# A change to a kernel

A Trainium2 kernel in Tile for eight cores. Each change is traced through the code before it is run; then its result is given, and at the end why.

## The reference

~~~python
import jax, jax.numpy as jnp
from jax import lax
import numpy as np
D_MODEL = 1024
BATCH = 1
SEQ = 1024
DEPTH = 1
CHUNK = 64
D_MIX = D_MODEL
D_HGRN = D_MIX // 2
D_CONV = D_MIX - D_HGRN
HGRN_HEAD_DIM = 128
HGRN_HEADS = D_HGRN // HGRN_HEAD_DIM
CONV_WIDTH = 3
CONV_GROUPS = 8
EPS = 1e-6
IN_COLS = 4 * D_HGRN + 4 * D_CONV
kernel_name = "hgrn2_shortconv_parallel_hybrid"
def rmsnorm(x, g):
    xf = x.astype(jnp.float32)
    y = xf * lax.rsqrt(jnp.mean(xf * xf, axis=-1, keepdims=True) + EPS)
    return (y * g.astype(jnp.float32)).astype(x.dtype)
def grouped_rmsnorm(x, g, n_groups):
    bsz, s, w = x.shape
    xf = x.astype(jnp.float32).reshape(bsz, s, n_groups, w // n_groups)
    y = xf * lax.rsqrt(jnp.mean(xf * xf, axis=-1, keepdims=True) + EPS)
    return (y.reshape(bsz, s, w) * g.astype(jnp.float32)).astype(x.dtype)
def hgrn2_chunkwise(q, log_f, k, v):
    bsz, s, h, dk = q.shape
    dv = v.shape[-1]
    nc = s // CHUNK
    def split(t):
        return t.reshape(bsz, nc, CHUNK, h, t.shape[-1]).transpose(0, 3, 1, 2, 4)
    q, log_f, k, v = (split(t).astype(jnp.float32) for t in (q, log_f, k, v))
    b = jnp.cumsum(log_f, axis=3)
    g = b[..., -1:, :]
    q_dec = q * jnp.exp(b)
    k_inv = k * jnp.exp(-b)
    k_end = k * jnp.exp(g - b)
    causal = jnp.tril(jnp.ones((CHUNK, CHUNK), dtype=bool))
    scores = jnp.einsum('bhnck,bhnsk->bhncs', q_dec, k_inv)
    scores = jnp.where(causal, scores, 0.0)
    o_intra = jnp.einsum('bhncs,bhnsv->bhncv', scores, v)
    chunk_update = jnp.einsum('bhnsk,bhnsv->bhnkv', k_end, v)
    chunk_decay = jnp.exp(g[..., 0, :])
    def step(state, inp):
        dec, upd = inp
        return dec[..., None] * state + upd, state
    s0 = jnp.zeros((bsz, h, dk, dv), jnp.float32)
    _, s_before = lax.scan(step, s0, (jnp.moveaxis(chunk_decay, 2, 0),
                                      jnp.moveaxis(chunk_update, 2, 0)))
    s_before = jnp.moveaxis(s_before, 0, 2)
    o_inter = jnp.einsum('bhnck,bhnkv->bhncv', q_dec, s_before)
    o = o_intra + o_inter
    return o.transpose(0, 2, 3, 1, 4).reshape(bsz, s, h, dv)
def causal_depthwise_conv(u, w):
    c = u.shape[-1]
    return lax.conv_general_dilated(
        u, w.astype(u.dtype)[:, None, :], window_strides=(1,),
        padding=[(CONV_WIDTH - 1, 0)],
        dimension_numbers=('NWC', 'WIO', 'NWC'), feature_group_count=c)
def setup_float32(seed: int = 0) -> dict:
    key = jax.random.key(0)
    ks = jax.random.split(key, 9)
    f32 = jnp.float32
    x = jax.random.normal(ks[0], (BATCH, SEQ, D_MODEL), f32)
    norm_gain = 1.0 + 0.02 * jax.random.normal(ks[1], (DEPTH, D_MODEL), f32)
    w_in = jax.random.normal(ks[2], (DEPTH, D_MODEL, IN_COLS), f32) * D_MODEL ** -0.5
    lb_logits = 1.0 + 0.1 * jax.random.normal(ks[3], (DEPTH + 1, D_HGRN), f32)
    conv_w = jax.random.normal(ks[4], (DEPTH, CONV_WIDTH, D_CONV), f32) * CONV_WIDTH ** -0.5
    hgrn_norm_gain = 1.0 + 0.02 * jax.random.normal(ks[5], (DEPTH, D_HGRN), f32)
    conv_norm_gain = 1.0 + 0.02 * jax.random.normal(ks[6], (DEPTH, D_CONV), f32)
    w_out = jax.random.normal(ks[7], (DEPTH, D_MIX, D_MODEL), f32) * D_MIX ** -0.5
    final_norm_gain = 1.0 + 0.02 * jax.random.normal(ks[8], (D_MODEL,), f32)
    return {"x": x, "norm_gain": norm_gain, "w_in": w_in, "lb_logits": lb_logits,
            "conv_w": conv_w, "hgrn_norm_gain": hgrn_norm_gain,
            "conv_norm_gain": conv_norm_gain, "w_out": w_out,
            "final_norm_gain": final_norm_gain}
def reference_float32(x, norm_gain, w_in, lb_logits, conv_w, hgrn_norm_gain,
              conv_norm_gain, w_out, final_norm_gain):
    bsz, s, _ = x.shape
    lower_bounds = jnp.cumsum(jax.nn.softmax(lb_logits.astype(jnp.float32), axis=0), axis=0)
    splits = [D_HGRN, 2 * D_HGRN, 3 * D_HGRN, 4 * D_HGRN,
              4 * D_HGRN + D_CONV, 4 * D_HGRN + 2 * D_CONV, 4 * D_HGRN + 3 * D_CONV]
    for l in range(DEPTH):
        h = rmsnorm(x, norm_gain[l])
        proj = jnp.einsum('bsd,dc->bsc', h, w_in[l])
        q, f_logit, i_in, z_a, u, gate_b, gate_c, z_b = jnp.split(proj, splits, axis=-1)
        lb = lower_bounds[l]
        f = lb + (1.0 - lb) * jax.nn.sigmoid(f_logit.astype(jnp.float32))
        log_f = jnp.log(f)
        k = 1.0 - f
        hs = (bsz, s, HGRN_HEADS, HGRN_HEAD_DIM)
        o_a = hgrn2_chunkwise(q.reshape(hs), log_f.reshape(hs), k.reshape(hs), i_in.reshape(hs))
        o_a = grouped_rmsnorm(o_a.reshape(bsz, s, D_HGRN).astype(x.dtype),
                              hgrn_norm_gain[l], HGRN_HEADS)
        o_a = o_a * jax.nn.silu(z_a)
        y_b = gate_b * causal_depthwise_conv(gate_c * u, conv_w[l])
        o_b = grouped_rmsnorm(y_b, conv_norm_gain[l], CONV_GROUPS) * jax.nn.silu(z_b)
        mixed = jnp.concatenate([o_a, o_b], axis=-1)
        x = x + jnp.einsum('bsc,cd->bsd', mixed, w_out[l])
    return rmsnorm(x, final_norm_gain)
_drawn_inputs = setup_float32
def setup_float32(seed=0):
    import zlib
    import numpy as np
    out = dict(_drawn_inputs(seed))
    spreads = {}
    factors = {}
    for name, (base, spread) in spreads.items():
        noise = np.random.default_rng([zlib.crc32(name.encode()), seed]).standard_normal(out[name].shape)
        drawn = base * np.exp(spread * noise) if base else spread * noise
        out[name] = __import__('jax').numpy.asarray(drawn.astype(out[name].dtype))
    for name, factor in factors.items():
        out[name] = (out[name] * factor).astype(out[name].dtype)
    return out
def setup_inputs():
    return {k: jnp.asarray(v).astype(jnp.bfloat16) for k, v in setup_float32(0).items()}
def reference(**inputs):
    out = reference_float32(**{k: v.astype(jnp.float32) for k, v in inputs.items()})
    return jax.tree.map(lambda v: v.astype(jnp.bfloat16), out)
~~~

## The kernel

This version passes the check below.

~~~python
import ml_dtypes
import numpy as np
import concourse.bass as bass
import concourse.tile as tile
from concourse import masks
from concourse import mybir
from concourse.kernels.custom_comms.operand import DstId, remote_transfer
from concourse.libnrt import (
    TRN2_NUM_CORES_PER_NODE,
    PhysicalAddress,
    get_dma_mask_from_physical,
    logical_to_physical_core_id,
)
NODE = TRN2_NUM_CORES_PER_NODE
FP = mybir.dt.float32
BF = mybir.dt.bfloat16
ACT = mybir.ActivationFunctionType
ALU = mybir.AluOpType
P = 128
T = 512
EPS = 1e-6
def input_shard_spec():
    pair = "hbm"
    return {
        "x": (None, ("core_a", "core_b"), None),
        "lb_logits": (None, pair),
        "conv_w": (None, None, pair),
        "hgrn_norm_gain": (None, pair),
        "conv_norm_gain": (None, pair),
    }
def _peer(node, lg, rank):
    src = logical_to_physical_core_id(lg, node, trn_type="TRN2")
    dst = logical_to_physical_core_id(lg - lg % 8 + rank, node, trn_type="TRN2")
    pa = PhysicalAddress.from_phys(dst)
    return DstId(rid=pa.rid, pnc=pa.pnc), get_dma_mask_from_physical(src, dst)
def _pick(mask, taken, n):
    free = [e for e in range(16) if (mask & ~taken) >> e & 1][:n]
    assert len(free) == n
    return sum(1 << e for e in free)
def kernel(tc: tile.TileContext, ins: dict, outs: list) -> None:
    nc = tc.nc
    x = ins["x"][0]
    w_in = ins["w_in"][0]
    w_out = ins["w_out"][0]
    out = outs[0][0]
    s = np.arange(P)
    tri = (s[:, None] % 64 <= s[None, :64]).astype(np.float32)
    blk = (s[:, None] // 64 == s[None, :] // 64).astype(np.float32) / 64.0
    ctab = nc.inline_tensor(np.concatenate([tri, blk], axis=1).astype(ml_dtypes.bfloat16), name="ctab")
    with (
        tc.sbuf_pool(name="sb", bufs=1) as sb,
        tc.psum_pool(name="ps", bufs=8) as ps,
    ):
        def bank(shape, dt=FP, name="bank"):
            return ps.tile(shape, dt, name=name, tag="bank")
        E = mybir.EngineType
        ms = tc.manual_schedule(engines={E.Activation, E.PE, E.DVE, E.Pool})
        ms.__enter__()
        nc.scalar.preload_act_table_set("silu_and_others")
        flat = lambda ap: ap.rearrange("p a c -> p (a c)")
        xt = []
        h_t = nc.tensor.partition_id() % 2
        xt = [sb.tile([P, 1024], BF, name=f"x{m}") for m in range(2)]
        nc.sync.dma_start(out=xt[0][:], in_=x[0:P, :])
        rows_g = sb.tile([8, P], BF, name="rows_g")
        NR = 14
        rows = sb.tile([NR, P], BF, name="rows")
        cst = sb.tile([P, 320], BF, name="cst")
        warm = sb.tile([P, T], BF, name="warm")
        nc.vector.memset(warm[:], 0.0)
        nc.scalar.dma_start(out=rows_g[:], in_=ins["norm_gain"][0].rearrange("(r c) -> r c", c=P))
        nc.scalar.dma_start(out=xt[1][:], in_=x[P : 2 * P, :])
        masks.make_identity(nc, cst[:, 0:P])
        nc.scalar.dma_start(out=rows[0:4, :], in_=ins["lb_logits"].rearrange("l (i c) -> (l i) c", c=P))
        nc.gpsimd.dma_start(out=rows[4:6, :], in_=ins["hgrn_norm_gain"].rearrange("l (i c) -> (l i) c", c=P))
        nc.gpsimd.dma_start(out=rows[6:8, :], in_=ins["conv_norm_gain"].rearrange("l (i c) -> (l i) c", c=P))
        nc.gpsimd.dma_start(out=rows[8:14, :], in_=ins["conv_w"][0].rearrange("j (i c) -> (j i) c", c=P))
        ident = cst[:, 0:128]
        tri2 = cst[:, 128:192]
        blkones = cst[:, 192:320]
        pid = nc.sync.partition_id()
        h_s = pid % 2
        col = dict(q=0, f=1, i=2, za=3, u=4, b=5, c=6, zb=7)
        w_v = w_in.rearrange("(k p) c -> p k c", p=P)
        W = {g: sb.tile([P, 8, 256], BF, name=f"w_{g}") for g in col}
        def load_w(g):
            for ks in (slice(0, 4), slice(4, 8)) if g == "f" else (slice(0, 8),):
                nc.sync.dma_start(out=W[g][:, ks, :], in_=w_v[:, ks, bass.ds(h_s * 256 + col[g] * 512, 256)])
        for g in ("f", "i", "q", "u", "c", "b", "zb", "za"):
            load_w(g)
            if g == "i":
                nc.sync.dma_start(out=cst[:, P:], in_=ctab[:, :])
        wo = sb.tile([P, 8, 1024], BF, name="wo")
        def load_wo(which):
            for n in which:
                row = ((h_s * 2 + n % 4) % 4) * P + n // 4 * 512
                nc.sync.dma_start(out=wo[:, n, :], in_=w_out[bass.ds(row, P), :])
        PK = 132
        pk_w = sb.tile([P, PK], FP, name="pk")
        s_in_w = sb.tile([P, 3, PK], FP, name="s_in")
        pk = pk_w[:].bitcast(BF)
        s_in = s_in_w[:].bitcast(BF)
        mix_in = [sb.tile([P, 2, P], BF, name=f"mix_in{i}") for i in range(2)]
        rb = sb.tile([P, 8, 1024], BF, name="rb")
        nhalf = sb.tile([P, 1], FP, name="nhalf")
        nc.gpsimd.memset(nhalf[:], -0.5)
        nc.gpsimd.memset(s_in_w[:], 0.0)
        coll = tc.collective(
            replica_groups=[list(range(8))],
            shared_outs=[s_in_w[:], mix_in[0][:], mix_in[1][:], rb[:]],
            sems=13,
        )
        cc = coll.__enter__()
        sem_s = cc.sems[0]
        sem_m = cc.sems[1:3]
        sem_o = [None] + list(cc.sems[3:10])
        sem_h = [None] + list(cc.sems[10:13])
        def arms():
            for arm in tc.SwitchCoreId([mybir.EngineType.Pool], n=4 * NODE):
                yield arm.node_id_4 & 1, arm.logical, arm.logical % 8
        ones = sb.tile([P, P], BF, name="ones")
        nc.vector.memset(ones[:], 1.0 / P)
        unit = sb.tile([P, P], BF, name="unit")
        nc.vector.memset(unit[:], 1.0)
        epst = sb.tile([P, 1], FP, name="epst")
        nc.vector.memset(epst[:], EPS)
        reset = sb.tile([P, 2, P], BF, name="reset")
        nc.vector.memset(reset[:], 1.0)
        nc.vector.memset(reset[:, :, 0:1], 0.0)
        sc = sb.tile([P, 4, P], BF, name="sc")
        nc.vector.memset(sc[:], 0.0)
        par_g = sb.tile([P, 8], FP, name="par_g")
        par = sb.tile([P, NR], FP, name="par")
        gain_a = lambda i: par[:, 4 + i : 5 + i]
        gain_b = lambda i: par[:, 6 + i : 7 + i]
        cw = lambda j, i: par[:, 8 + 2 * j + i : 9 + 2 * j + i]
        lbd = sb.tile([P, 5, 2], FP, name="lbd")
        fa = lambda i: lbd[:, 2, i : i + 1]
        fb = lambda i: lbd[:, 3, i : i + 1]
        nfb = lambda i: lbd[:, 4, i : i + 1]
        hT = sb.tile([P, 8, 256], BF, name="hT")
        ss = sb.tile([P, 4], FP, name="ss")
        rs = sb.tile([P, 2], FP, name="rs")
        diag = [sb.tile([P, P], BF, name=f"diag{m}") for m in range(2)]
        junk = [sb.tile([P, 1024], BF, name=f"junk{m}") for m in range(2)]
        wb = bank([P, T])
        for _ in range(3):
            nc.tensor.matmul(wb[:], warm[:, 0:P], warm[:], start=True, stop=True)
        def stat(m, cut):
            nc.scalar.activation(
                junk[m][:, 0:cut], xt[m][:, 0:cut], ACT.Square, scale=1.0 / 32, accum_out=ss[:, m : m + 1])
            if cut < 1024:
                nc.vector.scalar_tensor_tensor(
                    junk[m][:, cut:], xt[m][:, cut:], 1.0 / 1024, xt[m][:, cut:], ALU.mult, ALU.mult,
                    accum_out=ss[:, m + 2 : m + 3])
        def root(m, cut):
            c = ss[:, m : m + 1]
            if cut < 1024:
                nc.vector.tensor_scalar(c, c, ss[:, m + 2 : m + 3], EPS, ALU.add, ALU.add)
            else:
                nc.gpsimd.tensor_tensor(c, c, epst[:], ALU.add)
            nc.gpsimd.tensor_tensor(rs[:, m : m + 1], c, nhalf[:], ALU.pow)
        pp = bank([P, 8], BF)
        def trans(m):
            for k in range(8):
                if m == 0 and k == 4:
                    nc.tensor.transpose(pp[:, 0:8], rows_g[:], cst[0:8, 0:8])
                nc.tensor.matmul(
                    tp[2 * m + k // 4][:, k % 4, :], xt[m][:, k * P : (k + 1) * P], ident, start=True, stop=True)
        def evac_dve(m, k, n):
            nc.vector.tensor_tensor(
                hT[:, k : k + n, m * P : (m + 1) * P], tp[2 * m + k // 4][:, k % 4 : k % 4 + n, :],
                par_g[:, k : k + n].unsqueeze(2).to_broadcast([P, n, P]), ALU.mult)
        def evac_act(m, k):
            nc.scalar.activation(
                hT[:, k, m * P : (m + 1) * P], tp[2 * m + k // 4][:, k % 4, :], ACT.Copy, scale=par_g[:, k : k + 1])
        th = sb.tile([P, T], FP, name="th")
        lf = sb.tile([P, T], FP, name="lf")
        kk = sb.tile([P, T], FP, name="kk")
        b = sb.tile([P, 4, P], FP, name="b")
        be = sb.tile([P, 4, P], FP, name="be")
        enb = sb.tile([P, T], FP, name="enb")
        eb = sb.tile([P, 4, P], FP, name="eb")
        kinv = sb.tile([P, T], BF, name="kinv")
        rsb = sb.tile([P, 256], BF, name="rsb")
        tp = [bank([P, 4, P]) for _ in range(4)]
        pp2 = bank([P, NR], BF)
        CUT = 640
        stat(0, CUT)
        trans(0)
        root(0, CUT)
        nc.vector.tensor_copy(par_g[:], pp[:, 0:8])
        evac_dve(0, 0, 4)
        stat(1, 1024)
        trans(1)
        evac_dve(0, 4, 4)
        root(1, 1024)
        for k in (6, 7):
            evac_act(1, k)
        evac_dve(1, 0, 4)
        evac_dve(1, 4, 2)
        for m in range(2):
            nc.scalar.activation(diag[m][:], ident, ACT.Copy, scale=rs[:, m : m + 1])
        def raw(k):
            return hT[:, k, :]
        def full(k):
            return hn[:, k, :]
        def proj(acc, g, i, rhs, ks=range(8)):
            for k in ks:
                nc.tensor.matmul(acc, W[g][:, k, i * P : (i + 1) * P], rhs(k), start=(k == 0), stop=(k == 7))
        rs_ps = bank([P, 256])
        f_ps = [bank([P, 256]) for _ in range(2)]
        def f_part(m, i, ks=(0, 1, 2, 3, 6, 4, 5, 7)):
            t_ = slice(m * P, (m + 1) * P)
            for k in ks:
                nc.tensor.matmul(
                    f_ps[i][:, t_], W["f"][:, k, i * P : (i + 1) * P], hT[:, k, t_], start=(k == 0), stop=(k == 7))
        for ks in (range(4), range(4, 8)):
            for i in range(2):
                f_part(0, i, ks)
        f_part(1, 0)
        for m in range(2):
            nc.tensor.matmul(rs_ps[:, m * P : (m + 1) * P], unit[:], diag[m][:], start=True, stop=True)
        nc.tensor.transpose(pp2[:], rows[:], cst[0:NR, 0:NR])
        nc.vector.tensor_copy(par[:], pp2[:])
        nc.vector.tensor_sub(lbd[:, 0, :], par[:, 0:2], par[:, 2:4])
        f_part(1, 1)
        nc.scalar.copy(rsb[:], rs_ps[:])
        nc.scalar.activation(lbd[:, 1, :], lbd[:, 0, :], ACT.Tanh, scale=0.5)
        v_ps = bank([P, 2, 256])
        for m in range(2):
            for k in range(8):
                nc.tensor.matmul(v_ps[:, m, :], hT[:, k, m * P : (m + 1) * P], W["i"][:, k, :], start=(k == 0), stop=(k == 7))
        for i in range(2):
            sl = slice(i * 256, (i + 1) * 256)
            nc.vector.tensor_tensor(th[:, sl], f_ps[i][:], rsb[:], ALU.mult)
            nc.scalar.activation(th[:, sl], th[:, sl], ACT.Tanh, scale=0.5)
            if i == 0:
                nc.vector.tensor_scalar(lbd[:, 2, :], lbd[:, 1, :], 0.25, 0.75, ALU.mult, ALU.add)
                nc.vector.tensor_scalar(lbd[:, 3, :], lbd[:, 1, :], -0.25, 0.25, ALU.mult, ALU.add)
                nc.vector.tensor_scalar(lbd[:, 4, :], lbd[:, 1, :], 0.25, -0.25, ALU.mult, ALU.add)
        xr = sb.tile([P, 1024], BF, name="xr")
        fg = sb.tile([P, 1024], BF, name="fg")
        hn = sb.tile([P, 8, 256], BF, name="hn")
        zero = sb.tile([P, 1], FP, name="zero")
        nc.gpsimd.memset(zero[:], 0.0)
        nc.gpsimd.memset(pk_w[:], 0.0)
        rs2 = sb.tile([P, 256], BF, name="rs2")
        nc.gpsimd.tensor_tensor(rs2[:], rsb[:], rsb[:], ALU.mult)
        for k in range(8):
            nc.gpsimd.tensor_tensor(hn[:, k, :], hT[:, k, :], rsb[:], ALU.mult)
        over_heads = lambda row: row.unsqueeze(1).to_broadcast([P, 2, 256])
        heads = lambda ap: ap.rearrange("p (i t) -> p i t", i=2)
        nc.scalar.preload_act_table_set("natural_log_exp_and_others")
        halves = [(slice(i * 256, (i + 1) * 256), slice(2 * i, 2 * i + 2)) for i in range(2)]
        for i, (sl, s2) in enumerate(halves):
            nc.scalar.activation(lf[:, sl], th[:, sl], ACT.Ln, bias=fa(i), scale=fb(i))
            nc.vector.tensor_scalar(kk[:, sl], th[:, sl], nfb(i), fb(i), ALU.mult, ALU.add)
        dcw = sb.tile([P, 6, P], BF, name="dcw")
        for j in range(3):
            for i in range(2):
                nc.vector.tensor_scalar(dcw[:, 2 * j + i, :], ident, cw(j, i), None, ALU.mult)
        v = sb.tile([P, 2, 256], BF, name="v")
        def save_v(m):
            nc.scalar.activation(v[:, m, :], v_ps[:, m, :], ACT.Copy, scale=rs[:, m : m + 1])
        q_ps = bank([P, 2, 256])
        for i in range(2):
            proj(q_ps[:, i, :], "q", i, raw)
        for sl, s2 in halves:
            nc.vector.tensor_tensor_scan(flat(b[:, s2, :]), flat(reset[:]), lf[:, sl], 0.0, ALU.mult, ALU.add)
            nc.vector.tensor_tensor(be[:, s2, :], b[:, s2, :], b[:, s2, 63:64].to_broadcast([P, 2, P]), ALU.subtract)
        for i, (sl, s2) in enumerate(halves):
            save_v(i)
            nc.scalar.activation(enb[:, sl], flat(be[:, s2, :]), ACT.Exp, scale=-1.0)
            nc.vector.tensor_mul(kinv[:, sl], kk[:, sl], enb[:, sl])
        nc.scalar.activation(flat(eb[:]), flat(be[:]), ACT.Exp)
        e63 = sb.tile([P, 4], FP, name="e63")
        nc.scalar.activation(e63[:], b[:, :, 63], ACT.Exp)
        u_p = bank([P, 2, 256])
        for i in range(2):
            proj(u_p[:, i, :], "u", i, raw)
        c_p = bank([P, 2, 256])
        proj(c_p[:, 0, :], "c", 0, raw, range(2))
        kT_ps = bank([P, 4, P], BF)
        for n in range(4):
            nc.tensor.transpose(kT_ps[:, n, :], kinv[:, n * P : (n + 1) * P], ident)
        proj(c_p[:, 0, :], "c", 0, raw, range(2, 8))
        proj(c_p[:, 1, :], "c", 1, raw, range(1))
        kT = sb.tile([P, 4, P], BF, name="kT")
        nc.scalar.copy(kT[:], kT_ps[:])
        us = sb.tile([P, 2, 256], BF, name="us")
        ebr = sb.tile([P, 2, 256], FP, name="ebr")
        nc.gpsimd.tensor_tensor(ebr[:], heads(flat(eb[:])), over_heads(rsb[:]), ALU.mult)
        G = sb.tile([P, 2], FP, name="G")
        nc.vector.tensor_mul(G[:], eb[:, 0::2, 127], e63[:, 1::2])
        GE = sb.tile([P, 2], FP, name="GE")
        nc.gpsimd.tensor_tensor(GE[:], G[:], eb[:, 1::2, 127], ALU.mult)
        nc.vector.tensor_tensor(us[:], u_p[:], over_heads(rs2[:]), ALU.mult)
        up = bank([P, 4, P])
        for n in range(4):
            nc.tensor.matmul(up[:, n, :], kT[:, n, :], v[:, n % 2, n // 2 * P : (n // 2 + 1) * P], start=True, stop=True)
        proj(c_p[:, 1, :], "c", 1, raw, range(1, 8))
        ue = sb.tile([P, 2, P], FP, name="ue")
        X = sb.tile([P, 2, P], BF, name="X")
        nc.vector.tensor_tensor(ue[:], up[:, 1::2, :], eb[:, 1::2, 127:128].to_broadcast([P, 2, P]), ALU.mult)
        pf = sb.tile([P, 4], FP, name="pf")
        nc.gpsimd.tensor_copy(pf[:, 0::2], e63[:, 0::2])
        nc.gpsimd.tensor_tensor(pf[:, 1::2], e63[:, 0::2], G[:], ALU.mult)
        nc.gpsimd.tensor_tensor(pk_w[:, 130:132], pf[:, 1::2], eb[:, 1::2, 127], ALU.mult)
        for i in range(2):
            nc.vector.scalar_tensor_tensor(
                pk[:, i * P : (i + 1) * P], up[:, 2 * i, :], GE[:, i : i + 1], ue[:, i, :], ALU.mult, ALU.add)
        nc.vector.tensor_mul(pk[:, 256:260].rearrange("p (i c) -> p i c", i=2), c_p[:, :, 254:], us[:, :, 254:])
        for i in range(2):
            nc.scalar.activation(X[:, i, :], up[:, 2 * i, :], ACT.Copy, scale=G[:, i : i + 1])
        qd = sb.tile([P, 4, P], BF, name="qd")
        nc.vector.tensor_mul(heads(flat(qd[:])), q_ps[:], ebr[:])
        for node, lg, r in arms():
            tr, taken = [], 0
            for d in (1, 2, 3):
                dst, mask = _peer(node, lg, (r + 2 * d) % 8)
                mk = _pick(mask, taken, 4)
                taken |= mk
                tr.append(remote_transfer(
                    dst_ids=[dst], dma_engine_mask=mk, remote_sem=sem_s.sem,
                    src=pk_w[:] if r + 2 * d < 8 else zero[:], dst=s_in_w[:, d - 1, :] if r + 2 * d < 8 else s_in_w[:, d - 1, 0:1]))
            cc.remote_dma_fused(tr)
        nc.gpsimd.memset(xr[:, 0:1], 0.0)
        nc.sync.dma_start(out=xr[:], in_=x[bass.ds(h_s * P, P), :])
        load_wo([4, 5, 0, 1])
        nc.sync.dma_start(out=fg[:], in_=ins["final_norm_gain"][None, :].to_broadcast([P, 1024]))
        load_wo([6, 7, 2, 3])
        cc.wait_inc(sem_s, 12, acquire=[s_in_w[:]])
        b_p = bank([P, 2, 256])
        proj(b_p[:, 0, :], "b", 0, full)
        proj(b_p[:, 1, :], "b", 1, full, range(2))
        sd_ps = bank([P, 4, 64])
        sf_ps = bank([64, 4, 64])
        for n in range(4):
            lo, hi = kinv[:, n * P : n * P + 64], kinv[:, n * P + 64 : (n + 1) * P]
            nc.tensor.matmul(sd_ps[0:64, n, :], lo, qd[:, n, 0:64], start=True, stop=True)
            nc.tensor.matmul(sd_ps[64:128, n, :], hi, qd[:, n, 64:], start=True, stop=True)
            nc.tensor.matmul(sf_ps[:, n, :], lo, qd[:, n, 64:], start=True, stop=True)
        nc.scalar.copy(sc[0:64, :, 64:], sf_ps[:])
        qf = sb.tile([P, 4, P], BF, name="qf")
        nc.gpsimd.tensor_tensor(qf[:], qd[:], pf[:].unsqueeze(2).to_broadcast([P, 4, P]), ALU.mult)
        cu = sb.tile([P, 2, 258], BF, name="cu")
        nc.vector.tensor_mul(cu[:, :, 2:], c_p[:], us[:])
        for lo in (0, 64):
            part = slice(lo, lo + 64)
            nc.vector.tensor_tensor(
                sc[part, :, part], sd_ps[part], tri2[part].unsqueeze(1).to_broadcast([64, 4, 64]), ALU.mult)
        nc.vector.tensor_copy(cu[:, :, 0:2], s_in[:, 0, 256:260].rearrange("p (i c) -> p i c", i=2))
        sums = [sb.tile([P, 2, P], BF, name=f"sums{j}") for j in range(2)]
        for j in range(2):
            for i in range(2):
                c = slice(i * P, (i + 1) * P)
                nc.vector.scalar_tensor_tensor(
                    sums[j][:, i, :], sums[0][:, i, :] if j else s_in[:, 2, c],
                    s_in_w[:, 1 - j, 130 + i : 131 + i], s_in[:, 1 - j, c],
                    ALU.mult, ALU.add)
        t_b = bank([P, 12])
        t_p = [t_b[:, 0:4].rearrange("p (a c) -> p a c", c=1), t_b[:, 4:12].rearrange("p (a c) -> p a c", c=2)]
        y_ps = bank([P, 2, 256])
        zb_p = [bank([P, 256]) for _ in range(2)]
        o_ps = bank([P, T])
        r_b = bank([P, 4, P])
        za_p = bank([P, 2, 256])
        r_p = [bank([P, 4, P]), r_b]
        proj(b_p[:, 1, :], "b", 1, full, range(2, 8))
        bs = sb.tile([P, 2, 256], FP, name="bs")
        nc.scalar.copy(bs[:], b_p[:])
        proj(zb_p[0][:], "zb", 0, full, range(2))
        for i in range(2):
            for j in range(3):
                nc.tensor.matmul(y_ps[:, i, :], dcw[:, 2 * j + i, :], cu[:, i, j : j + 256], start=(j == 0), stop=(j == 2))
        yb = sb.tile([P, T], BF, name="yb")
        nc.vector.tensor_mul(heads(yb[:]), y_ps[:], bs[:])
        sq_b = sb.tile([P, T], BF, name="sq_b")
        nc.vector.tensor_mul(sq_b[:], yb[:], yb[:])
        blkc = lambda n: slice(n * P, (n + 1) * P)
        for n in range(4):
            nc.tensor.matmul(
                o_ps[:, blkc(n)], v[:, n % 2, n // 2 * P : (n // 2 + 1) * P], sc[:, n, :], start=(n == 0), stop=False, skip_group_check=True)
        for i in range(2):
            nc.tensor.matmul(o_ps[:, blkc(2 * i + 1)], X[:, i, :], qd[:, 2 * i + 1, :], start=False, stop=False, skip_group_check=True)
        for i in range(2):
            nc.tensor.matmul(
                o_ps[:, i * 256 : (i + 1) * 256], sums[1][:, i, :], flat(qf[:, 2 * i : 2 * i + 2, :]),
                start=False, stop=(i == 1), skip_group_check=True)
        sq_a = sb.tile([P, T], BF, name="sq_a")
        nc.scalar.activation(sq_a[:], o_ps[:], ACT.Square)
        lt = sb.tile([P, 12], FP, name="lt")
        rt = sb.tile([P, 4, 2], BF, name="rt")
        rw = [sb.tile([P, 4, g, P // g], BF, name=f"rw{g}") for g in (1, 2)]
        og = sb.tile([P, T], FP, name="og")
        def means(ab):
            sq, col_ = ((sq_a, ones[:, 0:1]) if ab == 0 else (sq_b, blkones[:, 0:P:64]))
            for n in range(4):
                nc.tensor.matmul(t_p[ab][:, n, :], sq[:, blkc(n)], col_, start=True, stop=True)
        def spread(ab):
            for n in range(4):
                nc.tensor.matmul(
                    r_p[ab][:, n, :], flat(rw[ab][:, n]), ident, start=(n == 0), stop=(n == 3), skip_group_check=True)
        cols = [slice(0, 320), slice(320, 672), slice(672, 896), slice(896, 1024)]
        acc = [o_ps[:, 0:320], flat(r_p[0][:])[:, 0:352], y_ps[:, 1, 0:224]]
        def residual(copy, n):
            copy(acc[n], xr[:, cols[n]])
        on = [sb.tile([P, T], BF, name=f"on{ab}") for ab in range(2)]
        def on1(i):
            c = halves[i][0]
            nc.vector.scalar_tensor_tensor(on[1][:, c], yb[:, c], gain_b(i), flat(r_p[1][:])[:, c], ALU.mult, ALU.mult)
        for i in range(2):
            nc.vector.tensor_scalar(og[:, i * 256 : (i + 1) * 256], o_ps[:, i * 256 : (i + 1) * 256], gain_a(i), None, ALU.mult)
        proj(zb_p[0][:], "zb", 0, full, range(2, 8))
        proj(zb_p[1][:], "zb", 1, full, range(1))
        means(1)
        means(0)
        nc.scalar.activation(lt[:], t_b[:], ACT.Ln, bias=epst[:])
        nc.scalar.activation(rt[:], lt[:, 4:12].rearrange("p (a c) -> p a c", c=2), ACT.Exp, scale=-0.5)
        nc.scalar.activation(
            rw[0][:, :, 0, :], lt[:, 0:4].unsqueeze(2).to_broadcast([P, 4, P]), ACT.Exp, scale=-0.5)
        nc.scalar.preload_act_table_set("silu_and_others")
        nc.vector.tensor_copy(rw[1][:], rt[:].unsqueeze(3).to_broadcast([P, 4, 2, 64]))
        residual(nc.vector.tensor_copy, 2)
        residual(nc.vector.tensor_copy, 0)
        proj(zb_p[1][:], "zb", 1, full, range(1, 8))
        proj(za_p[:, 0, :], "za", 0, full, range(2))
        spread(1)
        spread(0)
        on1(0)
        on1(1)
        nc.vector.tensor_mul(on[0][:], og[:], flat(r_p[0][:]))
        proj(za_p[:, 0, :], "za", 0, full, range(2, 8))
        proj(za_p[:, 1, :], "za", 1, full)
        sz = [sb.tile([P, T], BF, name=f"sz{ab}") for ab in range(2)]
        mix = [sb.tile([P, T], BF, name=f"mix{ab}") for ab in range(2)]
        for ab in (1, 0):
            for i in range(2):
                sl = halves[i][0]
                nc.scalar.activation(sz[ab][:, sl], (za_p[:, i, :], zb_p[i][:])[ab], ACT.Silu)
                nc.vector.tensor_mul(mix[ab][:, sl], on[ab][:, sl], sz[ab][:, sl])
            if ab:
                residual(nc.scalar.copy, 1)
        for node, lg, r in arms():
            dst, mask = _peer(node, lg, r ^ 1)
            for ab in (1, 0):
                tr, taken = [], 0
                for i in range(2):
                    mk = _pick(mask, taken, 8)
                    taken |= mk
                    c0 = i * 256 + (1 - r % 2) * P
                    tr.append(remote_transfer(
                        dst_ids=[dst], dma_engine_mask=mk, remote_sem=sem_m[ab].sem,
                        src=mix[ab][:, c0 : c0 + P], dst=mix_in[ab][:, i, :]))
                cc.remote_dma_fused(tr)
        nc.scalar.preload_act_table_set("natural_log_exp_and_others")
        pid_a = nc.scalar.partition_id()
        for ab in (1, 0):
            cc.wait_inc(sem_m[ab], 16, acquire=[mix_in[ab][:]])
        y = sb.tile([P, 1024], BF, name="y")
        yss = sb.tile([P, 9], FP, name="yss")
        yj = sb.tile([P, 1024], BF, name="yj")
        yo = sb.tile([P, 1024], BF, name="yo")
        acc.append(bank([P, 128])[:])
        nc.tensor.matmul(acc[3], ident, xr[:, cols[3]], start=True, stop=False, skip_group_check=True)
        def add_rows(lhsT, n):
            for a, c in zip(acc, cols):
                nc.tensor.matmul(a, lhsT, wo[:, n, c], start=False, stop=False, skip_group_check=True)
        for ab in (1, 0):
            for i in range(2):
                add_rows(mix[ab][:, bass.ds(h_t * P + i * 256, P)], 4 * ab + i)
        for n, (a, c) in enumerate(zip(acc, cols)):
            for ab in (1, 0):
                for i in range(2):
                    nc.tensor.matmul(
                        a, mix_in[ab][:, i, :], wo[:, 4 * ab + 2 + i, c], start=False, stop=(ab == 0 and i == 1), skip_group_check=True)
            nc.scalar.activation(yj[:, c], a, ACT.Square, scale=1.0 / 32, accum_out=yss[:, n : n + 1])
            nc.vector.tensor_tensor(y[:, c], a, fg[:, c], ALU.mult)
            if n < 3:
                nc.gpsimd.tensor_tensor(yss[:, 4 + n : 5 + n], yss[:, n : n + 1], yss[:, 3 + n : 4 + n] if n else epst[:], ALU.add)
        nc.scalar.activation(yss[:, 7:8], yss[:, 3:4], ACT.Ln, bias=yss[:, 6:7])
        nc.scalar.activation(yss[:, 8:9], yss[:, 7:8], ACT.Exp, scale=-0.5)
        lr = [slice(0, 512), slice(512, 1024)]
        for c in lr:
            nc.vector.tensor_scalar(yo[:, c], y[:, c], yss[:, 8:9], None, ALU.mult)
        ms.__exit__(None, None, None)
        via = {6: 3, 7: 5}
        back = {3: 6, 5: 7}
        for node, lg, r in arms():
            if r == 0:
                for k in (1, 2, 3):
                    for c, sem in zip(lr, (sem_h[k], sem_o[k])):
                        cc.wait_inc(sem, 16, acquire=[rb[:, k, c]])
                for k in range(4, 8):
                    cc.wait_inc(sem_o[k], 16 if k == 6 else 8, acquire=[rb[:, k, :]])
            else:
                def send(to, n, src, slot, sem):
                    dst, mask = _peer(node, lg, to)
                    cc.remote_dma_fused([remote_transfer(
                        dst_ids=[dst], dma_engine_mask=_pick(mask, 0, n), remote_sem=sem.sem, src=src, dst=slot)])
                if r < 4:
                    for c, sem in zip(lr, (sem_h[r], sem_o[r])):
                        send(0, 16, yo[:, c], rb[:, r, c], sem)
                else:
                    send(via.get(r, 0), 16 if r == 7 else 8, yo[:], rb[:, r, :], sem_o[r])
                if r in back:
                    k = back[r]
                    cc.wait_inc(sem_o[k], 8 if r == 3 else 16, acquire=[rb[:, k, :]])
                    send(0, 16 if r == 3 else 8, rb[:, k, :], rb[:, k, :], sem_o[k])
        coll.__exit__(None, None, None)
        def store(eng, idx, k, c, src):
            eng.dma_start(out=out[k * P : (k + 1) * P, c], in_=src, cond=(idx == 0))
        full_row = slice(0, 1024)
        sp, act = (nc.sync, pid), (nc.scalar, pid_a)
        store(*sp, 0, lr[0], yo[:, lr[0]])
        store(*act, 0, lr[1], yo[:, lr[1]])
        for q, k, n in ((sp, 1, 0), (act, 1, 1), (sp, 2, 0), (act, 3, 0), (sp, 4, 2), (act, 2, 1), (sp, 3, 1), (act, 5, 2), (sp, 6, 2), (act, 7, 2)):
            c = (lr + [full_row])[n]
            store(*q, k, c, rb[:, k, c])
~~~

## The check

Each version is built for the chip and then run in the instruction-level simulator with its race detector on. The run must end, and the outputs must be finite and agree with the reference within bounds. A version can fail by a data race, a semaphore race, a deadlock, NaN or inf, wrong values, a read of memory that it has not written, or a refusal by the build. The simulator fills memory that was never written with NaN and refuses most reads of bytes that still belong to an earlier tile. Tile gives a tile its slot at its first write; tiles of one tag take their slots in the order in which the code first writes them, while other ready work may be reordered; a deadlock over slots is found when the kernel is built.

## Change 1, to the kernel above

~~~diff
--- before.py
+++ after.py
@@ -256,8 +256,8 @@
         for i, (sl, s2) in enumerate(halves):
             nc.scalar.activation(lf[:, sl], th[:, sl], ACT.Ln, bias=fa(i), scale=fb(i))
             nc.vector.tensor_scalar(kk[:, sl], th[:, sl], nfb(i), fb(i), ALU.mult, ALU.add)
-        dcw = sb.tile([P, 6, P], BF, name="dcw")
-        for j in range(3):
+        dcw = sb.tile([P, 4, P], BF, name="dcw")
+        for j in range(2):
             for i in range(2):
                 nc.vector.tensor_scalar(dcw[:, 2 * j + i, :], ident, cw(j, i), None, ALU.mult)
         v = sb.tile([P, 2, 256], BF, name="v")
@@ -278,7 +278,10 @@
         nc.scalar.activation(e63[:], b[:, :, 63], ACT.Exp)
         u_p = bank([P, 2, 256])
         for i in range(2):
-            proj(u_p[:, i, :], "u", i, raw)
+            for k in range(8):
+                nc.tensor.matmul(
+                    u_p[:, i, :], W["u"][:, k, i * P : (i + 1) * P], raw(k), start=(i == 0 and k == 0),
+                    stop=(i == 1 and k == 7), skip_group_check=True)
         c_p = bank([P, 2, 256])
         proj(c_p[:, 0, :], "c", 0, raw, range(2))
         kT_ps = bank([P, 4, P], BF)
@@ -341,11 +344,16 @@
             nc.tensor.matmul(sd_ps[0:64, n, :], lo, qd[:, n, 0:64], start=True, stop=True)
             nc.tensor.matmul(sd_ps[64:128, n, :], hi, qd[:, n, 64:], start=True, stop=True)
             nc.tensor.matmul(sf_ps[:, n, :], lo, qd[:, n, 64:], start=True, stop=True)
-        nc.scalar.copy(sc[0:64, :, 64:], sf_ps[:])
         qf = sb.tile([P, 4, P], BF, name="qf")
         nc.gpsimd.tensor_tensor(qf[:], qd[:], pf[:].unsqueeze(2).to_broadcast([P, 4, P]), ALU.mult)
         cu = sb.tile([P, 2, 258], BF, name="cu")
         nc.vector.tensor_mul(cu[:, :, 2:], c_p[:], us[:])
+        t_b = bank([P, 12])
+        t_p = [t_b[:, 0:4].rearrange("p (a c) -> p a c", c=1), t_b[:, 4:12].rearrange("p (a c) -> p a c", c=2)]
+        y_ps = bank([P, 2, 256])
+        for i in range(2):
+            nc.scalar.activation(y_ps[:, i, :], cu[:, i, 2:], ACT.Copy, scale=cw(2, i))
+        nc.scalar.copy(sc[0:64, :, 64:], sf_ps[:])
         for lo in (0, 64):
             part = slice(lo, lo + 64)
             nc.vector.tensor_tensor(
@@ -359,9 +367,6 @@
                     sums[j][:, i, :], sums[0][:, i, :] if j else s_in[:, 2, c],
                     s_in_w[:, 1 - j, 130 + i : 131 + i], s_in[:, 1 - j, c],
                     ALU.mult, ALU.add)
-        t_b = bank([P, 12])
-        t_p = [t_b[:, 0:4].rearrange("p (a c) -> p a c", c=1), t_b[:, 4:12].rearrange("p (a c) -> p a c", c=2)]
-        y_ps = bank([P, 2, 256])
         zb_p = [bank([P, 256]) for _ in range(2)]
         o_ps = bank([P, T])
         r_b = bank([P, 4, P])
@@ -372,8 +377,9 @@
         nc.scalar.copy(bs[:], b_p[:])
         proj(zb_p[0][:], "zb", 0, full, range(2))
         for i in range(2):
-            for j in range(3):
-                nc.tensor.matmul(y_ps[:, i, :], dcw[:, 2 * j + i, :], cu[:, i, j : j + 256], start=(j == 0), stop=(j == 2))
+            for j in range(2):
+                nc.tensor.matmul(
+                    y_ps[:, i, :], dcw[:, 2 * j + i, :], cu[:, i, j : j + 256], start=False, stop=(j == 1), skip_group_check=True)
         yb = sb.tile([P, T], BF, name="yb")
         nc.vector.tensor_mul(heads(yb[:]), y_ps[:], bs[:])
         sq_b = sb.tile([P, T], BF, name="sq_b")
~~~

### Trace

1. Hunks, in order.
 - `dcw` shrinks from 6 to 4 blocks, its loop from `range(3)` to `range(2)`: taps 0 and 1 only.
 - `u_p` (tag "bank", [128,2,256] FP, one 2 KiB bank): start only at i=0,k=0, stop only at i=1,k=7.
 - `sc[0:64, :, 64:]`'s copy moves after two new ScalarE writes into `y_ps`; the `t_b`, `t_p` and `y_ps` calls move up.
 - The old declarations go.
 - The conv matmuls run j=0,1 with `start=False`.

2. `dcw`. Blocks written are 2j+i for j=0,1: 0,1,2,3. The matmuls read `dcw[:, 2 * j + i, :]` with the same j range, so 0..3. No read of blocks 4 or 5 remains, and SBUF use falls.

3. `u_p` alone. Does dropping the second start leave stale sums in columns 256-511? By the Trainium skill's PSUM page, a first_mm matmul clears the bits over the whole 2 KiB bank on the quadrants written. At i=0,k=0 all 512 columns' bits become clear, then 0-255 are set. At i=1,k=0 the bits of 256-511 are clear, so it overwrites and sets; k=1..7 add. Values are unchanged. After the group all 512 columns have the bit set; in the old code the start at i=1 left 0-255 clear. Readers (`us`) follow as before.

4. Operands of the seed. `nc.scalar.activation(y_ps[:, i, :], cu[:, i, 2:], ACT.Copy, scale=cw(2, i))`: output 256 fp32 in PSUM, legal for ScalarE; input bf16 256 columns, 2..257; scale is `par[:, 12+i]`, fp32 [128,1], written by `nc.vector.tensor_copy(par[:], pp2[:])` long before. `cu[:, :, 2:]` is written by the DVE multiply just above. Columns 0:2, written later, are not read by the seed. Tap j=2 used `cu[:, i, 2:258]` times cw(2,i), so the intended value matches. Taps 0 and 1 still wait for the boundary write to `cu[:, :, 0:2]`.

5. ScalarE order. The seed waits for `cu`, which needs `c_p` and `us`; the `sc` copy then waits behind it. Does `cu` need anything that the ACT queue holds back? `qf` is on Pool; `c_p`'s last matmul precedes the collective wait. The `sc` mask multiplications write other blocks of `sc`. No cycle among these. Tile orders the ACT write of `y_ps` before the PE writes to the same bank, so no bank conflict follows.

6. The accumulation. `start=False` at j=0: what decides add or overwrite? The same PSUM page says that ScalarE writes neither set nor clear has_written, and that a matmul without first_mm adds where the bit is set and overwrites where it is clear. So the seed survives only where the bank's previous matmuls left all 512 columns set. Nothing in the new lines sets them for `y_ps`; the `u_p` edit sets them in `u_p`'s bank. The question is whether `y_ps` gets that bank.

7. Order by tile() call: wb 0, pp 1, tp 2-5, pp2 6, rs_ps 7, f_ps 8-9, v_ps 10, q_ps 11, u_p 12, c_p 13, kT_ps 14, up 15, b_p 16, sd_ps 17, sf_ps 18, t_b 19, y_ps 20. Modulo 8, u_p is 4 and y_ps is 4. That count would fit the edit.

8. Slots go by first write, however. The first writes are wb 0, tp0 1, pp 2, tp1 3, tp2 4, tp3 5, f0 6, f1 7, rs_ps 8, pp2 9, v_ps 10, q_ps 11, u_p 12, c_p 13, kT_ps 14, up 15, b_p 16, sd_ps 17, sf_ps 18, y_ps 19. `t_b` is first written in `means(1)`, after the conv, so it no longer stands ahead of `y_ps`. In a rotation y_ps meets slot 3, the bank of `q_ps`.

9. Bits left by `q_ps`: `proj(q_ps[:, i, :], "q", i, raw)` starts at k=0 for each i. i=0 sets 0-255; i=1's start clears the bank, then sets 256-511. End: 0-255 clear, 256-511 set. For y_ps, i=0,j=0 overwrites columns 0-255, dropping the seed; j=1 adds. For i=1 both add onto the seed. Half of the convolution channels would lose tap 2.

10. A free pool instead of rotation: order by last access in the code gives pp2, rs_ps, f0, f1, v_ps, kT_ps, u_p, up, q_ps, c_p. With the earliest freed taken first, kT_ps and up take the slots of pp2 and rs_ps, b_p takes f0's, sd_ps f1's, sf_ps v_ps's, and y_ps kT_ps's. The kT transposes are bf16, which by that page clear bits and set none, so the seed would be lost in both halves. Only if `us` releases u_p before the kT copy finishes does y_ps reach u_p's bank. The allocator's choice among free slots is not printed.

11. Slots later: y_ps stays live to the end as acc[2]. After it come zb0, o_ps, zb1, t_b, za_p, r_p[1], r_p[0] and acc[3]. Eight are then held, and acc[3] needs one back: t_b, zb or za_p are read out before it. With any free slot accepted it proceeds. A strict rotation would point acc[3] (index 27, slot 3) at y_ps, live until after acc[3], which would be a build deadlock; allocation from a free pool, as Tile does, avoids that.

12. Remaining: sc's copy still precedes the o_ps matmuls, and `stop` has no effect on the bits. `yb` reads y_ps after the last conv matmul. The residual copy over `y_ps[:, 1, 0:224]` and its `start=False` matmuls need set bits in columns 256-479; the conv matmuls set them.

13. Weighing: everything closes except that the seed depends on bits inherited from the bank's last tenant. Counting by first write puts y_ps on a bank with clear bits in at least half its columns; only one allocation order leads to u_p's. The likeliest outcome is a finite output with the third tap missing, far outside the bounds. A slot deadlock at the build is the lesser possibility, and a pass rests on y_ps landing in u_p's bank.

Verdict before the run: it gives wrong values (chance of passing: 36 in 100).

### Result

The version passed the check.

## Why change 1 passed

A near version gave wrong values:

~~~text
AssertionError: relative error 1.608057e-01 > 2e-2
assert 0.16080566042662886 < 0.02
~~~

From that version to this one:

~~~diff
--- before.py
+++ after.py
@@ -279,5 +279,8 @@
         u_p = bank([P, 2, 256])
         for i in range(2):
-            proj(u_p[:, i, :], "u", i, raw)
+            for k in range(8):
+                nc.tensor.matmul(
+                    u_p[:, i, :], W["u"][:, k, i * P : (i + 1) * P], raw(k), start=(i == 0 and k == 0),
+                    stop=(i == 1 and k == 7), skip_group_check=True)
         c_p = bank([P, 2, 256])
         proj(c_p[:, 0, :], "c", 0, raw, range(2))
~~~

The riskiest point is that `nc.scalar.activation(y_ps[:, i, :], cu[:, i, 2:], ACT.Copy, scale=cw(2, i))` seeds PSUM while the taps follow with `start=False`. The deciding rule comes from the PSUM page. ScalarE writes neither set nor clear has_written, and such a matmul adds where the bit is set and overwrites where it is clear. So the third tap survives only if the bank's previous matmuls left all 512 columns set.

The line that keeps this right is `start=(i == 0 and k == 0)` on `u_p`. Its one start clears the bank, i=0 sets columns 0-255, and i=1 overwrites and sets 256-511 without clearing the first half.

In the near version, `proj(u_p[:, i, :], "u", i, raw)` starts again at i=1 and clears 0-255. The first taps then overwrite the seed for i=0, which loses the third tap on half of this core's convolution channels: finite values, and `0.16080566042662886 < 0.02` fails.

The two versions differ only in these flags, and the values in `u_p` are the same either way. In every other tile the matmuls begin with a start, so only `y_ps` can feel the bits that `u_p` leaves. So the runs show that `y_ps` takes `u_p`'s bank. The allocator's rule itself is not printed.

On a chip. No chip run of this version is shown, and a pass in the simulator leaves that open.

The trace in hindsight. Step 8 lists the first writes correctly, but its slot for `y_ps` is wrong. Step 9 states the bits that `q_ps` leaves correctly, but its lost tap rests on that slot. "In a rotation y_ps meets slot 3, the bank of `q_ps`" joined the first-write order to a modulo that nothing supports. Step 11 held the counter-evidence: that same rotation would put acc[3] (27, slot 3) on the live `y_ps` and deadlock the build. The pass excludes it.

Step 10's free pool agrees with the pass. First in, first out, `y_ps` takes the twelfth slot freed, after `wb`, `pp`, four `tp`, `pp2`, `rs_ps`, two `f_ps` and `v_ps`; the next is `kT_ps` or `u_p`. The step ranked them by code order and so gave `y_ps` the slot of `kT_ps`, although it then named the condition under which `u_p`'s slot comes first. But the `kT_ps` copy is on ScalarE and `us` is on VectorE, so code order does not say which frees its slot first.

The diff gave a strong sign: the `u_p` edit changes no value in `u_p`, only the bits left behind, and those serve nothing but a later tenant of that bank. Step 6 noticed this, and step 13 did not weigh it. Its likeliest outcome, a missing third tap, did not happen, and the slot deadlock named there is not in this version. Steps 3 and 6 stated the bit rules correctly.

To carry over. When an engine-written PSUM seed is followed by matmuls without a start, establish which tile last held that bank and which columns its matmuls have set since its last start. An edit to another tile's start flags that changes none of its values points to that tenant.
